# A change to a kernel

A Trainium2 kernel in raw Bass. Each change is traced through the code before it is run; then its result is given, and at the end why.

## The inputs

From the reference program:

~~~python
D_MODEL = 1024
BATCH = 1
SEQ = 1024
DEPTH = 1
MIX_WIDTH = D_MODEL
ATT_WIDTH = MIX_WIDTH // 2
POOL_WIDTH = MIX_WIDTH - ATT_WIDTH
HEAD_DIM = 64
N_Q_HEADS = ATT_WIDTH // HEAD_DIM
N_KV_HEADS = 2
Q_PER_KV = N_Q_HEADS // N_KV_HEADS
KV_WIDTH = N_KV_HEADS * HEAD_DIM
Q_BLOCK = 128
GRID_W = 64
AXIS_ROPE_DIM = HEAD_DIM // 2
ROPE_THETA = 10000.0
POOL_WINDOWS = (2, 4, 8, 16)
N_POOL_GROUPS = len(POOL_WINDOWS)
POOL_GROUP_DIM = POOL_WIDTH // N_POOL_GROUPS
IN_PROJ_WIDTH = ATT_WIDTH + 2 * KV_WIDTH + POOL_WIDTH
D_FF = 2816
CONV_W = 3
N_MOD = 6
EPS = 1e-6
CTX_LEN = 256
W_CONV = 512
W_FNO = 512
N_FGROUPS = 4
N_HEADS = 8
W_ATTN = N_HEADS * HEAD_DIM
WIN_H = 8
WIN_W = 16
Q_BLOCK_W = 16
K_BLOCK_W = 2 * WIN_W
N_BRANCH = 3
NEG_INF = -1e30
D_IN = 4 * W_CONV + 2 * W_FNO + 4 * W_ATTN + N_BRANCH * D_MODEL
KV_LO = 4 * W_CONV + 2 * W_FNO + W_ATTN
KV_HI = KV_LO + 2 * W_ATTN
_drawn_inputs = setup_inputs
def setup_inputs(seed=0):
    out = dict(first_inputs(seed))
    for name, value in second_inputs(seed + 1).items():
        if name != "x":
            out[name + "_2"] = value
    return out
def setup_inputs(seed=0):
    import zlib
    import numpy as np
    out = dict(_drawn_inputs(seed))
    spreads = {}
    factors = {'b_ada': 5.099,
     'norm1_g': 8.0,
     'q_norm_g': 8.0,
     'k_norm_g': 8.0,
     'pool_scale': 2.876,
     'norm2_g': 8.0,
     'conv_b': 8.0,
     'ctx_2': 6.136,
     'c_ctx_2': 2.859,
     'norm_g_2': 3.98,
     'b_ada_2': 8.0,
     'b_in_2': 8.0,
     'b_conv_2': 64.0,
     'rpb_2': 200.0}
    for name, (base, spread) in spreads.items():
        noise = np.random.default_rng([zlib.crc32(name.encode()), seed]).standard_normal(out[name].shape)
        drawn = base * np.exp(spread * noise) if base else spread * noise
        out[name] = __import__('jax').numpy.asarray(drawn.astype(out[name].dtype))
    for name, factor in factors.items():
        out[name] = (out[name] * factor).astype(out[name].dtype)
    return out
~~~

## The kernel

This version passes the check below. Parts that the changes do not touch are left out, as marked.

~~~python
import math
from contextlib import ExitStack, contextmanager
import numpy as np
import concourse.bass as bass
from concourse import mybir
F32 = mybir.dt.float32
F32R = mybir.dt.float32r
ACT = mybir.ActivationFunctionType
ALU = mybir.AluOpType
AX = mybir.AxisListType
P = 128
D = 1024
T = 1024
KD = D // P
TT = T // P
HALF = 512
HD = 64
# ... lines 18 to 21 left out
POOL_W = (2, 4, 8, 16)
GRID = 64
ROWS = T // GRID
CTX = 256
KH, KW, QW = 8, 32, 16
NLOC = 12 * KW
NB = GRID // QW
# ... lines 29 to 31 left out
KCS = [min(max(n * QW - 8, 0), GRID - KW) for n in range(NB)]
KIND = [0, 1, 1, 2]
SCALE = HD ** -0.5
NKEY = NLOC + CTX
NCH = 4 * NB + 2
# ... lines 37 to 63 left out
N_ATT2 = _n
N_F = N_ATT2 + 16
# ... lines 66 to 84 left out
        self.eng, self.sem, self.done, self.before = eng, sem, 0, 0
# ... lines 86 to 97 left out
        self.before, self.done = 0, first + count * each
def build(nc, A, out):
    ctx = ExitStack()
    with ctx:
        BASE = 16512
        def at(name, kb, shape, dt=F32):
            return nc.alloc_sbuf_tensor_at(name, shape, dt, offset=BASE + int(kb * 1024))
        def sem(name):
            return ctx.enter_context(nc.semaphore(name))
        XT = at("XT", 0, [P, KD, T])
        QN = at("QN", 0, [P, 4, T])
        KN = at("KN", 16, [P, T])
# ... lines 110 to 112 left out
        QST = [at(f"QST{s}", 24 + 4 * s, [P, NQ, P], F32R) for s in range(2)]
        HH = at("HH", 32, [P, KD, T], F32R)
        HL = at("HL", 64, [P, KD, T], F32R)
        SQ = [at(f"SQ{s}", 64 + 4 * s, [P, T]) for s in range(2)]
# ... lines 117 to 127 left out
        SQS = at("SQS", 72, [P, T])
# ... lines 129 to 138 left out
        UP = at("UP", 128, [P, T + 2 * PAD])
        WINS = [at("WIN0", 132.5, [P, T + 2 * PAD]), at("WIN1", 137, [P, T + 2 * PAD])]
        GH = at("GH", 96, [P, 8, T], F32R)
        GL = at("GL", 128, [P, 8, T], F32R)
        CX = at("CX", 152, [P, KD, CTX])
# ... lines 144 to 154 stand in the diff
        K2L = at("K2L", 142, [P, 2, T + CTX], F32R)
        Q2S = at("Q2S", 184, [P, 2, T], F32R)
        K2H = at("K2H", 192, [P, 2, T], F32R)
        CBF = at("CBF", 96, [P, 4, T])
# ... lines 159 to 167 left out
        CBL = at("CBL", 96, [P, 4, T], F32R)
        CBH = at("CBH", 112, [P, 4, T], F32R)
        S = at("S", 0, [P, KD, T])
# ... lines 171 to 182 left out
        EV = [at(f"EV{s}", 184 + 4 * s, [P, T]) for s in range(2)]
# ... lines 184 to 203 left out
        NBI = at("NBI", small + 1.4375, [P, 8])
        SUM = at("SUM", small + 1.46875, [P, 8])
        RC = at("RC", small + 1.5, [P, 8])
# ... lines 207 to 213 left out
        ident, one, eps, zero = con("ident", P), con("one", 1), con("eps", 1), con("zero", 1)
        acc = ctx.enter_context(nc.psum_tensor("acc", [P, 2, T], F32))
        turn = ctx.enter_context(nc.psum_tensor("turn", [P, T], F32))
        bank6 = ctx.enter_context(nc.psum_tensor("bank6", [P, HALF], F32))
        bank7 = ctx.enter_context(nc.psum_tensor("bank7", [P, HALF], F32))
# ... lines 219 to 227 left out
        acc_done, acc_read, post_done = sem("acc_done"), sem("acc_read"), sem("post_done")
# ... lines 229 to 248 left out
        silu_done = sem("silu_done")
        cx_in, csq_ready, cstat_done, csd_ready, crs_ready, crb_done = (
# ... lines 251 to 260 stand in the diff
        cbh_ready, cbl_ready = sem("cbh_ready"), sem("cbl_ready")
        dft_in, fold_ready, chan_done, vw_ready, seq_done, sb_ready, y_ready, brh_ready = (
            sem("dft_in"), sem("fold_ready"), sem("chan_done"), sem("vw_ready"), sem("seq_done"), sem("sb_ready"),
            sem("y_ready"), sem("brh_ready"))
# ... lines 265 to 275 left out
        def _(sp):
            def load_w(n, slot, name, index, k, first=False):
                if not first:
                    sp.wait_ge(w_split, n - 1)
                sp.dma_start(WF[slot][:, 0:k, :], A[name][index, :, :].rearrange("p (k n) -> p k n", n=P)
                             if isinstance(index, int) else
                             A[name][bass.ds(index, 1), :, :].rearrange("a p (k n) -> (a p) k n", n=P)
                             ).then_inc(w_in[slot], 16)
# ... lines 284 to 288 left out
            w8 = 0
# ... lines 290 to 329 left out
            with sp.Fori(1, 4) as it:
                for s in range(2):
                    src = A["ada"][bass.ds(it * 2 + (16 + s), 1), :, :].rearrange("a p i -> (a p) i")
# ... lines 333 to 383 left out
            sp.wait_ge(post_done, N_ATT2)
            sp.dma_start(out.rearrange("k p t -> p k t"), XT[:, :, :]).then_inc(x_saved, 16)
            load_w(N_ATT2 + 3, 1, "w8", w8 + 3, KD)
# ... lines 387 to 414 stand in the diff
            def gate_weights(n0, w8, w4):
                with sp.Fori(0, KD) as it:
                    load_w(it * 2 + n0, 0, "w8", it + w8, KD)
# ... lines 418 to 440 left out
        def _(pool):
# ... lines 442 to 455 left out
            def stack_queries(it, s, step, done=None):
# ... lines 457 to 460 left out
                else:
# ... lines 462 to 465 left out
                    dst = QST[s % 2][64:128, :, :].rearrange("p (i j) q -> p i j q", j=2)[:, :, b, :]
# ... lines 467 to 500 left out
            for g, gk in enumerate(GROUPS):
# ... lines 502 to 504 left out
                with pool.Fori(0, 4) as it:
                    for s in range(2):
# ... lines 507 to 513 stand in the diff
                split_w(N_ATT2 + n, n % 2, KD)
            normalise2(0, 0)
            def attend2(it, last):
# ... lines 517 to 529 left out
        def _(pe):
# ... lines 531 to 612 left out
            def gemm(n, slot, hi, lo, k_n=KD, context=None, last_chunk=None):
                pe.wait_ge(w_split, n + 1)
                if not isinstance(n, int) or n >= 2:
                    pe.wait_ge(acc_read, n - 1)
                if context is not None:
                    context_gemm(context, slot, k_n)
                for k in range(k_n):
                    if k == k_n - 1 and last_chunk is not None:
                        pe.wait_ge(post_done, last_chunk)
                    for w, x in ((WH, hi), (WH, lo), (WL, hi)):
                        for c in range(2):
                            last = pe.matmul(acc[:, slot, HALF * c:HALF * c + HALF], w[slot][:, k, :],
                                             x[:, k, HALF * c:HALF * c + HALF],
                                             start=(k == 0 and w is WH and x is hi), stop=(k == k_n - 1 and w is WL))
                last.then_inc(acc_done, 1)
# ... lines 628 to 779 left out
            pe.wait_ge(cxn_ready, 1)
# ... lines 781 to 793 stand in the diff
                j, half, c = u // 8 % 2, u // 4 % 2, u % NB
                a = acc[:, u % 2, :]
# ... lines 796 to 798 left out
                if isinstance(it, int) and it == 0 and u < 2:
                    pe.wait_ge(acc_read, N_ATT2 + 4)
                else:
# ... lines 802 to 809 stand in the diff
            def piece(n, slot, ks):
                if 0 in ks:
                    pe.wait_ge(w_split, n + 1)
                for k in ks:
                    for w, x in ((WH, HH), (WH, HL), (WL, HH)):
                        for c in range(2):
                            mm = pe.matmul(turn[:, HALF * c:HALF * c + HALF], w[slot][:, k, :],
                                           x[:, k, HALF * c:HALF * c + HALF],
                                           start=(k == 0 and w is WH and x is HH), stop=(k == KD - 1 and w is WL))
                if KD - 1 in ks:
                    mm.then_inc(acc_done, 1)
# ... lines 821 to 827 stand in the diff
                    if u == 2:
                        pe.wait_ge(c2_read, it * 2 + 3)
                    piece(n, 0, range(4 * u - 8, 4 * u - 4))
                elif u in (4, 5, 6, 7):
                    if u == 4:
                        pe.wait_ge(acc_read, n + 1)
                    piece(n + 1, 1, range(2 * u - 8, 2 * u - 6))
                elif u == 8:
                    pe.wait_ge(acc_read, n + 2)
                    pe.wait_ge(w_split, n + 3)
                    context_gemm(turn, 0)
                elif u in (9, 10, 11):
                    if u == 9:
                        pe.wait_ge(c2_read, it * 2 + 4)
                    piece(n + 2, 0, (range(0, 4), range(4, 6), range(6, 8))[u - 9])
                elif u == 12:
                    pe.wait_ge(acc_read, n + 3)
# ... lines 845 to 910 stand in the diff
            gemm(N_ATT2 + 2, 0, HH, HL, context=bank6)
            gemm(N_ATT2 + 3, 1, HH, HL)
            pe.wait_ge(acc_read, N_ATT2 + 3)
# ... lines 914 to 919 stand in the diff
                attend2(it, False)
            attend2(3, True)
            pe.wait_ge(exp2_done, 64)
            pe.wait_ge(o2_ready, 65)
            COS_T, SIN_T = DFT[:, 0:4 * HALF], DFT[:, 4 * HALF:8 * HALF]
            COS_C, SIN_C = DFT[:, 8 * HALF:8 * HALF + P], DFT[:, 8 * HALF + P:8 * HALF + 2 * P]
            SIGNS = DFT[0:1, 8 * HALF + 2 * P:NDFT]
            def channels(it):
                pe.wait_ge(dft_in, 16)
                pe.wait_ge(fold_ready, it + 1)
                pe.wait_ge(y_ready, it * 2 + 1)
                for f, c, o in ((FE, COS_C, 0), (FO, SIN_C, HALF)):
                    for t in range(4):
                        pe.matmul(turn[:, o + P * t:o + P * t + P], f[:, P * t:P * t + P], c, start=True, stop=True)
                pe.matmul(bank6[0:1, 0:P], FE[:, HALF:HALF + 1], COS_C, start=True, stop=True)
                pe.matmul(bank6[:, P:P + 1], COS_C, ALT[:, 2:3], start=True, stop=True).then_inc(chan_done, 1)
            def tokens(it):
                pe.wait_ge(vw_ready, it * 2 + 2)
                for t in range(4):
                    pe.matmul(bank7[:, :], VW[:, t, :], COS_T[:, HALF * t:HALF * t + HALF], start=(t == 0), stop=False)
                pe.matmul(bank7[:, :], VROW[0:1, :], SIGNS, start=False, stop=True)
# ... lines 941 to 955 stand in the diff
                    gemm(it * 2 + n0, 0, HH, HL)
# ... lines 957 to 969 left out
        def _(act):
# ... lines 971 to 1019 left out
            for n in range(N_OUT1):
# ... lines 1021 to 1024 left out
                src, slot = acc[:, n % 2, :], n % 2
# ... lines 1026 to 1050 left out
            act.activation(QSD[:, :, :], bank6[:, 64:64 + TT * NQ].rearrange("p (t h) -> p t h", h=NQ), ACT.Sqrt, bias=eps,
                           scale=1.0 / HD).then_inc(qsd_ready, 1)
            act.wait_ge(cond_in, 64)
            act.activation(C1B[:, :], C1B[:, :], ACT.Silu).then_inc(cond_ready, 1)
            def stack_queries(it, s):
# ... lines 1056 to 1061 left out
                for b in range(2):
                    dst = QST[s % 2][0:64, :, :].rearrange("p (i j) q -> p i j q", j=2)[:, :, b, :]
                    act.activation(dst, QH[64 * b:64 * b + 64, :, :].bitcast(F32), ACT.Copy).then_inc(qst_act, 1)
            def exponents(it, u):
                act.wait_ge(nb_ready, it * 16 + (u + 1))
                act.activation(EX[u % 4][:, :], acc[:, u % 2, :], ACT.Exp, bias=NBI[:, u % 2:u % 2 + 1],
                               scale=-1.0, accum_out=SUM[:, u % 2:u % 2 + 1]).then_inc(exp_done, 1)
# ... lines 1069 to 1139 left out
            for g, gk in enumerate(GROUPS):
# ... lines 1141 to 1144 left out
                if g == 2:
                    act.wait_ge(cstat_done, 1)
                    act.activation(SD2[:, :], bank6[:, 16:18], ACT.Sqrt, bias=eps, scale=1.0 / D).then_inc(csd_ready, 1)
                with act.Fori(1, gk) as it:
                    gated_chunk(g, it)
                if g == 2:
# ... lines 1151 to 1155 left out
                    act.activation(HCH[:, :, :], CX[:, :, :], ACT.Copy).then_inc(hch_ready, 1)
                if g == 2:
                    squares(2, N_DOWN[g])
            modulate_by_halves(2, lambda k: MOD2[:, k, 0:1])
# ... lines 1160 to 1166 stand in the diff
                for half in range(2):
                    dst = Q2[:, HALF * half:HALF * half + HALF].rearrange("p (n r c) -> p n r c", n=NB, c=QW)
                    ins = act.activation(dst, src[:, HALF * half:HALF * half + HALF].rearrange("p (r n c) -> p n r c", n=NB, c=QW),
# ... lines 1170 to 1182 stand in the diff
                src = K2[HD * j:HD * j + HD, :]
                act.activation(K2H[HD * b:HD * b + HD, j, :], src[:, 0:T], ACT.Copy)
# ... lines 1185 to 1209 stand in the diff
            def next_pair(it, u):
                n, p = it * 4 + (N_ATT2 + 4), it + 1
                if u == 1:
                    act.wait_ge(c2_done, p * 2 + 1)
                    act.wait_ge(k2_split, p * 4)
                    context_keys(p, turn)
                elif u == 3:
                    act.wait_ge(acc_done, n + 1)
                    act.activation(SUM[:, 2:3], eps, ACT.Copy)
                    keys(p, turn[:, :])
                elif u in (5, 6):
                    if u == 5:
                        act.wait_ge(scores2_done, it * 16 + 8)
                        act.wait_ge(acc_read, n + 1)
                    keys_high(0, u - 5)
                elif u == 7:
                    act.wait_ge(acc_done, n + 2)
                    act.wait_ge(q2_split, p * 2)
                    queries(p, turn)
                elif u == 8:
                    act.wait_ge(c2_done, p * 2 + 2)
                    context_values(p, turn)
                elif u == 9:
                    act.wait_ge(acc_read, n + 2)
                    queries_high(0)
                elif u == 11:
                    act.wait_ge(acc_done, n + 3)
# ... lines 1237 to 1243 stand in the diff
                        act.wait_ge(scores2_done, it * 16 + 16)
                    keys_high(1, u - 13)
                elif u == 15:
# ... lines 1247 to 1264 stand in the diff
            keys(0, acc[:, 0, :])
            act.wait_ge(c2_done, 1)
            context_keys(0, bank7)
            act.wait_ge(acc_done, n + 2)
            queries(0, acc[:, 1, :])
            act.wait_ge(c2_read, 1)
# ... lines 1271 to 1277 left out
            act.wait_ge(acc_done, n + 3)
            local_values(0, acc[:, 0, :])
            keys_high(1, 0)
            keys_high(1, 1)
# ... lines 1282 to 1294 stand in the diff
                act.activation(VW[:, :, :], turn[:, :].rearrange("p (c d) -> p c d", d=P), ACT.Copy).then_inc(vw_ready, 1)
                act.activation(VROW[0:1, :], bank6[0:1, 0:P], ACT.Copy)
                act.activation(ALT[:, 3:4], bank6[:, P:P + 1], ACT.Copy).then_inc(vw_ready, 1)
            def tokens(it):
                act.wait_ge(seq_done, it + 1)
# ... lines 1300 to 1321 stand in the diff
                    n = it * 2 + n0
                    evac_wait(n)
                    act.activation(EV[0][:, :], acc[:, 0, :], ACT.Sigmoid, bias=b_in(it + b0)).then_inc(acc_read, 1)
                    evac_wait(n + 1)
                    act.activation(EV[1][:, :], acc[:, 1, :], ACT.Copy).then_inc(acc_read, 1)
                    if last:
                        act.wait_ge(sums_ready, it + 1)
                        act.activation(SH[:, bass.ds(it, 1), :], S[:, bass.ds(it, 1), :], ACT.Copy).then_inc(sh_ready, 1)
# ... lines 1330 to 1344 left out
        def _(dve):
            steps = Steps(dve, dve_step)
            def link(ins):
                steps.did(ins)
                steps.settle()
# ... lines 1350 to 1399 left out
            def modulation(w, cond, out):
                ins = dve.scalar_tensor_tensor(out=w, in0=w, scalar=1.0, in1=cond[:, :], op0=ALU.mult, op1=ALU.mult, accum_out=out)
                ins.then_inc(ada_used, 1)
            for k in range(1, KD):
                dve.wait_ge(sq_ready, k + 1)
                ins = dve.tensor_tensor(SQ1[:, 0, :], SQ1[:, 0, :], SQ1[:, k, :], ALU.add)
# ... lines 1406 to 1684 left out
            for g, gk in enumerate(GROUPS):
# ... lines 1686 to 1698 left out
                if g == 2:
# ... lines 1700 to 1702 left out
                    dve.wait_ge(hch_ready, 1)
                    dve.tensor_tensor(HCL[:, :, :], CX[:, :, :], HCH[:, :, :].bitcast(F32), ALU.subtract).then_inc(hcl_ready, 1)
# ... lines 1705 to 1716 stand in the diff
            def gather2(it, u):
                j, half, c = u // 8, u // 4 % 2, u % NB
                if u == 0:
                    dve.wait_ge(acc_read, it * 4 + (N_ATT2 + 4))
# ... lines 1721 to 1728 stand in the diff
                dve.tensor_tensor(K2L[rows, j, 0:T], src[:, 0:T], K2H[hi, j, :].bitcast(F32), ALU.subtract)
                dve.tensor_tensor(K2L[rows, j, T:], src[:, T:], KC2H[hi, j, :].bitcast(F32), ALU.subtract).then_inc(k2_split, 1)
# ... lines 1731 to 1734 left out
            def attend2(it, last):
                for u in range(16):
                    if u < 15 or not last:
# ... lines 1738 to 1747 stand in the diff
                        if u in (7, 8):
                            keys_low(it + 1, 0, u - 7)
# ... lines 1750 to 1753 left out
                gather2(it, 15)
            keys_low(0, 0, 0)
# ... lines 1756 to 1761 stand in the diff
            invert_sums2(0, 0)
            with steps.loop(3, 16) as it:
                attend2(it, False)
            attend2(3, True)
# ... lines 1766 to 1777 stand in the diff
                steps.did(dve.tensor_copy(FE[:, 0:HALF + 1:HALF], u[:, 0:HALF + 1:HALF]))
                pairs = u[:, :].rearrange("p (t a) -> p a t", a=2)
                link(dve.tensor_reduce(ALT[:, 0:2], pairs, AX.X, ALU.add))
                dve.tensor_tensor(ALT[:, 2:3], ALT[:, 0:1], ALT[:, 1:2], ALU.subtract).then_inc(fold_ready, 1)
            def unfold(it):
# ... lines 1783 to 1785 left out
                dve.tensor_tensor(y[:, HALF + 1:T], bank7[:, HALF - 1:0:-1], SB[:, HALF - 1:0:-1], ALU.add).then_inc(y_ready, 1)
# ... lines 1787 to 1789 left out
                dve.wait_ge(acc_read, it * 2 + (N_F + 2))
                dve.tensor_tensor(CV[1][:, :], y[:, :], EV[1][:, :], ALU.mult).then_inc(y_ready, 1)
                dve.wait_ge(brh_ready, it + 1)
                dve.tensor_tensor(BRL[:, block_of(it), :], CV[1][:, :], BRH[:, block_of(it), :].bitcast(F32), ALU.subtract
# ... lines 1794 to 1799 stand in the diff
            unfold(3)
            with dve.Fori(0, KD) as it:
                dve.wait_ge(acc_read, it * 2 + (N_GF + 2))
                dve.tensor_tensor(S[:, bass.ds(it, 1), :], EV[0][:, :], EV[1][:, :], ALU.mult).then_inc(post_done, 2)
            def gates(n0, last=False):
                with steps.loop(KD, 1) as it:
# ... lines 1806 to 1808 left out
                    if last:
                        dve.tensor_tensor(s, s, CV[0][:, :], ALU.add).then_inc(sums_ready, 1)
# ... lines 1811 to 1862 left out
def layout(x):
# ... lines 1864 to 1918 left out
    ang = pos[d // 32] * inv[d % 16][:, None]
    rope = np.stack([np.cos(ang), np.sin(ang)]).astype(np.float32)
# ... lines 1921 to 1931 stand in the diff
            dc = np.clip(kc[None] - qc[:, None] + QW - 1, 0, 2 * QW - 2)
            bias[:, :, 3 * half + kind] = np.where(ok[None], f["rpb_2"][0][:, dr, dc], np.float32(NEG))
# ... lines 1934 to 1936 left out
    rows = lambda m: m.reshape(4, P, HALF).transpose(1, 0, 2).reshape(P, -1)
# ... lines 1938 to 1959 left out
~~~

## The check

Each version is built for the chip and then run in the instruction-level simulator with its race detector on. The run must end, and the outputs must be finite and agree with the reference within bounds. A version can fail by a data race, a semaphore race, a deadlock, NaN or inf, wrong values, a read of memory that it has not written, or a refusal by the build. The simulator fills memory that was never written with NaN and refuses most reads of bytes that still belong to an earlier tile.

## Change 1, to the kernel above

~~~diff
--- before.py
+++ after.py
@@ -144,11 +144,14 @@
         SQC = at("SQC", 120, [P, KD, CTX])
         HCH = at("HCH", 120, [P, KD, CTX], F32R)
         HCL = at("HCL", 152, [P, KD, CTX], F32R)
-        BIAS = [at(f"BIAS{half}", 4.5 * half, [P, 3, NLOC]) for half in range(2)]
-        VT2 = at("VT2", 9, [P, NB * ROWS * KW + CTX])
-        VTOK2 = at("VTOK2", 18, [P, 2, NCH, HD])
-        PT2 = [at("PT20", 27, [P, NKEY]), at("PT21", 117, [P, NKEY])]
-        EX2 = [at(f"EX2{s}", kb, [P, NKEY]) for s, kb in enumerate((112, 114.5, 29.5, 135))]
+        BIAS = at("BIAS", 0, [P, 3, NLOC])
+        V2 = at("V2", 4.5, [P, T + CTX])
+        VTOK2 = at("VTOK2", 9.5, [P, 2, NCH, P], F32R)
+        PT2H = [at(f"PT2H{s}", kb, [P, NKEY], F32R) for s, kb in enumerate((27.5, 117))]
+        PT2L = [at(f"PT2L{s}", kb, [P, HALF], F32R) for s, kb in enumerate((30, 135))]
+        PT2M = [at(f"PT2M{s}", kb, [P, P], F32R) for s, kb in enumerate((119.5, 137))]
+        EX2 = [at(f"EX2{s}", kb, [P, NKEY]) for s, kb in enumerate((112, 114.5))]
+        O2 = at("O2", 137.5, [HD, P])
         K2 = at("K2", 128, [P, T + CTX])
         KC2H = at("KC2H", 133, [P, 2, CTX], F32R)
         Q2 = at("Q2", 138, [P, T])
@@ -251,10 +254,11 @@
             sem("cx_in"), sem("csq_ready"), sem("cstat_done"), sem("csd_ready"), sem("crs_ready"), sem("crb_done"))
         cxn_ready, ch_ready, hch_ready, hcl_ready = sem("cxn_ready"), sem("ch_ready"), sem("hch_ready"), sem("hcl_ready")
         x_saved, x_back = sem("x_saved"), sem("x_back")
-        bias_in = [sem("bias_in0"), sem("bias_in1")]
+        bias_in = [sem(f"bias_in{kind}") for kind in range(3)]
         q2_hi, q2_split, k2_hi, k2_split = sem("q2_hi"), sem("q2_split"), sem("k2_hi"), sem("k2_split")
         vt2_done, vtok2_ready = sem("vt2_done"), sem("vtok2_ready")
         c2_done, c2_read = sem("c2_done"), sem("c2_read")
+        vtok2_low, pt2_low, o2_half, gated2 = sem("vtok2_low"), sem("pt2_low"), sem("o2_half"), sem("gated2")
         scores2_done, nb2_ready, exp2_done, exn2_ready, pt2_done, pt2_ready, pv2_done, o2_ready = (
             sem("scores2_done"), sem("nb2_ready"), sem("exp2_done"), sem("exn2_ready"), sem("pt2_done"), sem("pt2_ready"),
             sem("pv2_done"), sem("o2_ready"))
@@ -387,28 +391,29 @@
             sp.wait_ge(x_saved, 16)
             sp.wait_ge(xn_ready, chunk_base(3))
             def load_bias(it, i):
-                head, half = i // 2, i % 2
-                if not isinstance(it, int) or i >= 2:
-                    sp.wait_ge(nb2_ready, it * 16 + 4 * (i - 1))
-                src = (A["bias"][2 * it + head] if isinstance(it, int) else
-                       A["bias"][bass.ds(it * 2 + head, 1), :, :, :].rearrange("a p k n -> (a p) k n"))
-                sp.dma_start(BIAS[half][:, :, :], src[:, 3 * half:3 * half + 3, :]).then_inc(bias_in[half], 16)
-            for i in range(2):
-                load_bias(0, i)
+                for kind, used in enumerate((1, 3, 4)):
+                    if not isinstance(it, int) or i > 0:
+                        sp.wait_ge(nb2_ready, it * 16 + (4 * i - 4 + used))
+                    c = 3 * (i % 2) + kind
+                    src = (A["bias"][2 * it + i // 2] if isinstance(it, int) else
+                           A["bias"][bass.ds(it * 2 + i // 2, 1), :, :, :].rearrange("a p k n -> (a p) k n"))
+                    sp.dma_start(BIAS[:, kind, :], src[:, c, :]).then_inc(bias_in[kind], 16)
+            load_bias(0, 0)
             for s in range(2):
                 load_w(N_ATT2 + 4 + s, s, "w8", w8 + 4 + s, KD)
             with sp.Fori(0, 3) as it:
                 for i in range(4):
                     load_w(it * 4 + (N_ATT2 + 6 + i), i % 2, "w8", it * 4 + (w8 + 6 + i), KD)
-                    load_bias(it, i + 2)
+                    load_bias(it, i + 1)
+            load_bias(3, 1)
             load_bias(3, 2)
             load_bias(3, 3)
             w8 += 16
-            sp.wait_ge(nb2_ready, 64)
-            sp.wait_ge(pt2_done, 129)
+            for s in range(2):
+                load_w(N_F + 2 + s, s, "w8", w8 + 2 + s, KD)
             sp.wait_ge(pv2_done, 64)
             sp.dma_start(DFT[:, :], A["dft"]).then_inc(dft_in, 16)
-            with sp.Fori(1, 4) as it:
+            with sp.Fori(2, 4) as it:
                 for s in range(2):
                     load_w(it * 2 + (N_F + s), s, "w8", it * 2 + (w8 + s), KD)
             w8 += 8
@@ -507,7 +512,7 @@
                         split_w(it * 2 + (N_DOWN[g] + s), s, gk)
             def normalise2(u0, u):
                 pool.wait_ge(rc_ready, u0 + (64 + u + 1))
-                x, r = EX2[u % 4], RC[:, u % 2:u % 2 + 1]
+                x, r = EX2[u % 2], RC[:, u % 2:u % 2 + 1]
                 pool.tensor_tensor(x[:, 0:FEW], x[:, 0:FEW], r.to_broadcast([P, FEW]), ALU.mult).then_inc(exn2_ready, 1)
                 pool.tensor_scalar(x[:, FEW:], x[:, FEW:], r, 1.0, ALU.mult, ALU.mult).then_inc(exn2_ready, 1)
             for n in range(5):
@@ -781,13 +786,13 @@
             def turn_values(p, j):
                 pe.transpose(turn[:, 0:P], ident, ident)
                 for c in range(NCH - 2):
-                    mm = pe.transpose(turn[:, HD * c:HD * c + HD], VT2[HD * j:HD * j + HD, P * c:P * c + P],
+                    t = 4 * GRID * (c % 4) + 4 * KCS[c // 4]
+                    mm = pe.transpose(turn[:, HD * c:HD * c + HD], V2[HD * j:HD * j + HD, t:t + P],
                                       ident[HD * j:HD * j + HD, HD * j:HD * j + HD])
                 mm.then_inc(vt2_done, 1)
             def turn_context(j):
-                for c in range(NCH - 2, NCH):
-                    at = P + HD * c - 768
-                    mm = pe.transpose(bank7[:, at:at + HD], VT2[HD * j:HD * j + HD, P * c:P * c + P],
+                for c in range(2):
+                    mm = pe.transpose(bank7[:, 3 * P + HD * c:3 * P + HD * c + HD], V2[HD * j:HD * j + HD, T + P * c:T + P * c + P],
                                       ident[HD * j:HD * j + HD, HD * j:HD * j + HD])
                 return mm
             def scores2(it, u):
@@ -802,8 +807,8 @@
                     pe.wait_ge(exp2_done, it * 16 + (u - 1))
                 q = Q2S[:, j, HALF * half + P * c:HALF * half + P * c + P]
                 for part in (K2H, K2L):
-                    rows = part[:, j, 0:T].rearrange("p (r c) -> p r c", c=GRID)
-                    pe.matmul(a[:, P:P + NLOC], q, rows[:, 4 * half:4 * half + 12, KCS[c]:KCS[c] + KW],
+                    rows = part[:, j, 0:T].rearrange("p (b x) -> p b x", x=4 * GRID)
+                    pe.matmul(a[:, P:P + NLOC], q, rows[:, half:half + 3, 4 * KCS[c]:4 * KCS[c] + P],
                               start=(part is K2H), stop=(part is K2L))
                 pe.matmul(a[:, HALF:HALF + CTX], q, KC2H[:, j, :], start=True, stop=False)
                 pe.matmul(a[:, HALF:HALF + CTX], q, K2L[:, j, T:], start=False, stop=True).then_inc(scores2_done, 1)
@@ -821,7 +826,7 @@
             def next_pair(it, u):
                 n = it * 4 + (N_ATT2 + 4)
                 if u == 1:
-                    pe.wait_ge(vtok2_ready, it * 4 + 4)
+                    pe.wait_ge(vtok2_low, it * 4 + 4)
                     pe.wait_ge(w_split, n + 1)
                     context_gemm(turn, 0)
                 elif u in (2, 3):
@@ -845,66 +850,66 @@
                     turn_values(it + 1, 0)
                 elif u in (13, 14):
                     if u == 13:
-                        pe.wait_ge(vtok2_ready, it * 4 + 6)
+                        pe.wait_ge(vtok2_low, it * 4 + 6)
                     piece(n + 3, 1, (range(0, 4), range(4, 6))[u - 13])
+            def first_of_f(u):
+                if u in range(1, 8):
+                    if u == 1:
+                        pe.wait_ge(vtok2_low, 16)
+                    piece(N_F, 0, (0, 1) if u == 1 else (u,))
+                elif u in range(9, 16):
+                    if u == 9:
+                        pe.wait_ge(acc_read, N_F + 1)
+                    piece(N_F + 1, 1, (0, 1) if u == 9 else (u - 8,))
             def turn_first(it, u):
                 pe.wait_ge(exn2_ready, it * 32 + (2 * u + 2))
                 if u > 0:
-                    pe.wait_ge(pt2_ready, it * 32 + (2 * u - 1))
+                    pe.wait_ge(pt2_low, it * 32 + (2 * u - 1))
                 for k in range(4):
-                    mm = pe.transpose(bank6[:, P * k:P * k + P], EX2[u % 4][:, P * k:P * k + P], ident)
+                    mm = pe.transpose(bank6[:, P * k:P * k + P], EX2[u % 2][:, P * k:P * k + P], ident)
                 mm.then_inc(pt2_done, 1)
-            def turn_last(it, u, bank, context=None):
-                if bank is bank7:
-                    pe.wait_ge(o2_ready, it * 16 + (u + 1))
-                else:
-                    pe.wait_ge(pt2_ready, it * 32 + 2 * u)
-                mm = pe.transpose(bank[:, 0:P], EX2[u % 4][:, HALF:NKEY], ident)
+            def turn_last(it, u, context=None):
+                pe.wait_ge(o2_ready, it * 16 + (u + 1))
+                mm = pe.transpose(bank7[:, 0:P], EX2[u % 2][:, HALF:NKEY], ident)
                 if context is not None:
                     mm = turn_context(context)
                 mm.then_inc(pt2_done, 1)
-            def values2(it, u):
+            def values2(it, u, last):
                 j, half, c = u // 8, u // 4 % 2, u % NB
-                if u == 0:
-                    pe.wait_ge(vtok2_ready, it * 4 + 3)
-                if u == 8:
-                    pe.wait_ge(vtok2_ready, it * 4 + 4)
-                pe.wait_ge(pt2_ready, it * 32 + (2 * u + 2))
+                if u in (0, 8) or u == 12 and not last:
+                    pe.wait_ge(vtok2_low, it * 4 + {0: 3, 8: 4, 12: 5}[u])
+                pe.wait_ge(pt2_low, it * 32 + (2 * u + 2))
                 for k in range(NKEY // P):
                     kc = 4 * c + half + k if k < 3 else 4 * NB + k - 3
-                    mm = pe.matmul(bank7[0:HD, P:2 * P], VTOK2[:, j, kc, :], PT2[u % 2][:, P * k:P * k + P],
-                                   start=(k == 0), stop=(k == NKEY // P - 1))
+                    low = PT2L[u % 2][:, P * k:P * k + P] if k < 4 else PT2M[u % 2][:, :]
+                    for x in (PT2H[u % 2][:, P * k:P * k + P], low):
+                        mm = pe.matmul(bank7[:, P:2 * P], VTOK2[:, j, kc, :], x,
+                                       start=(k == 0 and x is not low), stop=(k == NKEY // P - 1 and x is low))
                 mm.then_inc(pv2_done, 1)
             def attend2(it, last):
                 for u in range(16):
                     if u < 14 or not last:
                         scores2(it, u + 2)
                     turn_first(it, u)
-                    if last and u > 0:
-                        if u == 1:
-                            pe.wait_ge(vtok2_ready, it * 4 + 4)
-                        turn_last(it, u, turn)
                     if u > 0:
-                        if u == 13 and not last:
-                            pe.wait_ge(vtok2_ready, it * 4 + 5)
-                        if last:
-                            pe.wait_ge(o2_ready, it * 16 + u)
-                        values2(it, u - 1)
+                        values2(it, u - 1, last)
                     if u == 0:
                         pe.wait_ge(acc_read, it * 4 + (N_ATT2 + 4))
-                        pe.wait_ge(vtok2_ready, it * 4 + 2)
                         turn_values(it, 1)
-                        turn_last(it, u, bank7, context=1)
-                    elif not last and u < 15:
-                        next_pair(it, u)
-                        turn_last(it, u, bank7, context=0 if u == 12 else None)
-                    elif not last:
-                        piece(it * 4 + (N_ATT2 + 7), 1, (6,))
-                        turn_last(it, u, bank7)
-                        piece(it * 4 + (N_ATT2 + 7), 1, (7,))
-                if last:
-                    pe.wait_ge(o2_ready, it * 16 + 16)
-                values2(it, 15)
+                        turn_last(it, u, context=1)
+                    elif u == 15:
+                        n = N_F + 1 if last else it * 4 + (N_ATT2 + 7)
+                        if not last:
+                            piece(n, 1, (6,))
+                        turn_last(it, u)
+                        piece(n, 1, (7,))
+                    else:
+                        if last:
+                            first_of_f(u)
+                        else:
+                            next_pair(it, u)
+                        turn_last(it, u, context=0 if u == 12 and not last else None)
+                values2(it, 15, last)
             pe.wait_ge(hcl_ready, 1)
             halves_pair(N_ATT2, 2, context=bank7)
             pe.wait_ge(xn_ready, chunk_base(3))
@@ -914,6 +919,7 @@
             pe.wait_ge(c2_read, 2)
             turn_values(0, 0)
             turn_context(0).then_inc(pt2_done, 1)
+            pe.wait_ge(vtok2_low, 2)
             scores2(0, 0)
             scores2(0, 1)
             with pe.Fori(0, 3) as it:
@@ -941,15 +947,13 @@
                 for t in range(4):
                     mm = pe.matmul(bank6[:, :], VW[:, 4 + t, :], SIN_T[:, HALF * t:HALF * t + HALF], start=(t == 0), stop=(t == 3))
                 mm.then_inc(seq_done, 1)
-            gemm(N_F, 0, HH, HL)
-            gemm(N_F + 1, 1, HH, HL)
-            channels(0)
-            with pe.Fori(1, 4) as it:
-                n = it * 2 + N_F
+            with pe.Fori(0, 3) as it:
+                n = it * 2 + (N_F + 2)
                 gemm(n, 0, HH, HL)
-                tokens(it - 1)
+                channels(it)
                 gemm(n + 1, 1, HH, HL)
-                channels(it)
+                tokens(it)
+            channels(3)
             tokens(3)
             def gates(n0, hi, lo, sem_, value):
                 with pe.Fori(0, KD) as it:
@@ -1160,7 +1164,9 @@
             def b_in(j):
                 return vec("b_in_2", j)
             def keys(p, src):
-                act.activation(K2[:, 0:T], src, ACT.Identity, bias=b_in(p + 28)).then_inc(acc_read, 1)
+                act.activation(K2[:, 0:T].rearrange("p (b c r) -> p b c r", c=GRID, r=4),
+                               src.rearrange("p (b r c) -> p b c r", c=GRID, r=4), ACT.Identity, bias=b_in(p + 28)
+                               ).then_inc(acc_read, 1)
             def context_keys(p, src):
                 act.activation(K2[:, T:], src[:, 0:CTX], ACT.Identity, bias=b_in(p + 28)).then_inc(c2_read, 1)
             def queries(p, src):
@@ -1170,13 +1176,11 @@
                                          ACT.Identity, bias=column_at(BQ8, p), scale=-SCALE)
                 ins.then_inc(acc_read, 1)
             def context_values(p, src):
-                act.activation(VT2[:, NB * HALF:], src[:, 0:CTX], ACT.Identity, bias=b_in(p + 32)).then_inc(c2_read, 1)
+                act.activation(V2[:, T:], src[:, 0:CTX], ACT.Identity, bias=b_in(p + 32)).then_inc(c2_read, 1)
             def local_values(p, src):
-                v = src.rearrange("p (r c) -> p r c", c=GRID)
-                for b in range(NB):
-                    dst = VT2[:, HALF * b:HALF * b + HALF].rearrange("p (r c) -> p r c", c=KW)
-                    ins = act.activation(dst, v[:, :, KCS[b]:KCS[b] + KW], ACT.Identity, bias=b_in(p + 32))
-                ins.then_inc(acc_read, 1)
+                act.activation(V2[:, 0:T].rearrange("p (b c r) -> p b c r", c=GRID, r=4),
+                               src.rearrange("p (b r c) -> p b c r", c=GRID, r=4), ACT.Identity, bias=b_in(p + 32)
+                               ).then_inc(acc_read, 1)
             def branch_gate(p, src):
                 act.activation(CBF[:, block_of(p), :], src, ACT.Silu, bias=b_in(p + 36)).then_inc(acc_read, 1)
             def keys_high(j, b):
@@ -1185,25 +1189,24 @@
                 act.activation(KC2H[HD * b:HD * b + HD, j, :], src[:, T:], ACT.Copy).then_inc(k2_hi, 1)
             def queries_high(j):
                 act.activation(Q2S[0:HD, j, :], Q2[HD * j:HD * j + HD, :], ACT.Copy).then_inc(q2_hi, 1)
+            def context_by_key(p, j):
+                act.activation(VTOK2[:, j, NCH - 2:, 0:HD], bank7[:, 3 * P:].rearrange("p (c d) -> p c d", d=HD), ACT.Copy
+                               ).then_inc(vtok2_ready, 1)
             def values_by_key(p, j):
-                if isinstance(p, int) and j == 0:
-                    act.wait_ge(pt2_done, 1)
-                act.activation(VTOK2[:, j, NCH - 2:, :], bank7[:, 3 * P:].rearrange("p (c d) -> p c d", d=HD), ACT.Copy
-                               ).then_inc(vtok2_ready, 1)
                 act.wait_ge(vt2_done, p * 2 + (j + 1))
-                act.activation(VTOK2[:, j, 0:NCH - 2, :], turn[:, :].rearrange("p (c d) -> p c d", d=HD), ACT.Copy
+                act.activation(VTOK2[:, j, 0:NCH - 2, 0:HD], turn[:, :].rearrange("p (c d) -> p c d", d=HD), ACT.Copy
                                ).then_inc(vtok2_ready, 1)
             def turned_first(it, u):
                 act.wait_ge(pt2_done, it * 32 + (2 * u + 2))
                 if u >= 2:
                     act.wait_ge(pv2_done, it * 16 + (u - 1))
-                act.activation(PT2[u % 2][:, 0:HALF], bank6[:, :], ACT.Copy).then_inc(pt2_ready, 1)
-            def turned_last(it, u, bank):
+                act.activation(PT2H[u % 2][:, 0:HALF], bank6[:, :], ACT.Copy).then_inc(pt2_ready, 1)
+            def turned_last(it, u):
                 act.wait_ge(pt2_done, it * 32 + (2 * u + 3))
-                act.activation(PT2[u % 2][:, HALF:NKEY], bank[:, 0:P], ACT.Copy).then_inc(pt2_ready, 1)
+                act.activation(PT2H[u % 2][:, HALF:NKEY], bank7[:, 0:P], ACT.Copy).then_inc(pt2_ready, 1)
             def exponents2(it, u):
                 act.wait_ge(nb2_ready, it * 16 + (u + 1))
-                act.activation(EX2[u % 4][:, :], acc[:, u % 2, P:P + NKEY], ACT.Exp, bias=NBI[:, u % 2:u % 2 + 1], scale=-1.0,
+                act.activation(EX2[u % 2][:, :], acc[:, u % 2, P:P + NKEY], ACT.Exp, bias=NBI[:, u % 2:u % 2 + 1], scale=-1.0,
                                accum_out=SUM[:, u % 2:u % 2 + 1]).then_inc(exp2_done, 1)
             def column_at(x, c):
                 return x[:, c:c + 1] if isinstance(c, int) else x[:, bass.ds(c, 1)]
@@ -1237,7 +1240,6 @@
                     act.activation(SUM[:, 3:4], eps, ACT.Copy)
                     local_values(p, turn[:, :])
                 elif u == 12:
-                    act.wait_ge(pv2_done, it * 16 + 8)
                     values_by_key(p, 0)
                 elif u in (13, 14):
                     if u == 13:
@@ -1247,18 +1249,30 @@
                     queries_high(1)
                     act.wait_ge(acc_done, n + 4)
                     branch_gate(p, turn[:, :])
+            def first_of_f(u):
+                if u == 8:
+                    act.wait_ge(acc_done, N_F + 1)
+                    act.wait_ge(scores2_done, 56)
+                    act.activation(EV[0][:, :], turn[:, :], ACT.Identity, bias=b_in(16)).then_inc(acc_read, 1)
+                elif u == 15:
+                    act.wait_ge(acc_done, N_F + 2)
+                    act.activation(EV[1][:, :], turn[:, :], ACT.Silu, bias=b_in(20)).then_inc(acc_read, 1)
             def attend2(it, last):
                 for u in range(16):
                     turned_first(it, u)
-                    if last and u > 0:
-                        turned_last(it, u, turn)
+                    turned_last(it, u)
+                    if u == 0:
+                        context_by_key(it, 1)
+                    elif u == 12 and not last:
+                        act.wait_ge(pv2_done, it * 16 + 8)
+                        context_by_key(it + 1, 0)
                     if u < 14 or not last:
                         exponents2(it, u + 2)
-                    if not last or u == 0:
-                        turned_last(it, u, bank7)
                     if u == 0:
                         values_by_key(it, 1)
-                    elif not last:
+                    elif last:
+                        first_of_f(u)
+                    else:
                         next_pair(it, u)
             n = N_ATT2
             act.wait_ge(acc_done, n + 1)
@@ -1282,13 +1296,15 @@
             queries_high(1)
             act.wait_ge(acc_done, n + 4)
             branch_gate(0, acc[:, 1, :])
+            act.wait_ge(pt2_done, 1)
+            context_by_key(0, 0)
             values_by_key(0, 0)
             exponents2(0, 0)
             exponents2(0, 1)
             with act.Fori(0, 3) as it:
                 attend2(it, False)
             attend2(3, True)
-            act.wait_ge(o2_ready, 65)
+            act.wait_ge(gated2, 64)
             act.activation(CBH[:, :, :], CBF[:, :, :], ACT.Copy).then_inc(cbh_ready, 1)
             def channels(it):
                 act.wait_ge(chan_done, it + 1)
@@ -1300,22 +1316,16 @@
                 act.activation(SB[:, :], bank6[:, :], ACT.Copy).then_inc(sb_ready, 1)
                 act.wait_ge(y_ready, it * 2 + 3)
                 act.activation(BRH[:, block_of(it), :], CV[1][:, :], ACT.Copy).then_inc(brh_ready, 1)
-            def project(it):
+            with act.Fori(1, 4) as it:
                 n = it * 2 + N_F
                 act.wait_ge(acc_done, n + 1)
-                if isinstance(it, int):
-                    act.wait_ge(post_done, N_F)
-                else:
-                    act.wait_ge(fold_ready, it)
+                act.wait_ge(fold_ready, it)
                 act.activation(EV[0][:, :], acc[:, 0, :], ACT.Identity, bias=b_in(it + 16)).then_inc(acc_read, 1)
-                if not isinstance(it, int):
-                    tokens(it - 1)
+                channels(it - 1)
+                tokens(it - 1)
                 evac_wait(n + 1)
                 act.activation(EV[1][:, :], acc[:, 1, :], ACT.Silu, bias=b_in(it + 20)).then_inc(acc_read, 1)
-                channels(it)
-            project(0)
-            with act.Fori(1, 4) as it:
-                project(it)
+            channels(3)
             tokens(3)
             def gates(n0, b0, last=False):
                 with act.Fori(0, KD) as it:
@@ -1705,12 +1715,27 @@
                 residual_tiles(N_DOWN[g], ffn_gate, 2 if g == 2 else None)
             normed_by_halves(2, N_DOWN[2] + KD - 1, ffn_gate, lambda k: A3[:, k, 0:1], lambda k: MOD2[:, k, 0:1])
             def largest2(it, u):
-                g, c, a = u // 4, u % NB, acc[:, u % 2, :]
-                if c == 0:
-                    dve.wait_ge(bias_in[g % 2], it * 32 + (16 * (g // 2) + 16))
+                c, a = u % NB, acc[:, u % 2, :]
+                if c != 2:
+                    dve.wait_ge(bias_in[KIND[c]], it * 64 + (16 * (u // 4) + 16))
                 dve.wait_ge(scores2_done, it * 16 + (u + 1))
-                link(dve.tensor_tensor(a[:, P:P + NLOC], a[:, P:P + NLOC], BIAS[g % 2][:, KIND[c], :], ALU.subtract))
+                link(dve.tensor_tensor(a[:, P:P + NLOC], a[:, P:P + NLOC], BIAS[:, KIND[c], :], ALU.subtract))
                 dve.tensor_reduce(NBI[:, u % 2:u % 2 + 1], a[:, P:P + NKEY], AX.X, ALU.min).then_inc(nb2_ready, 1)
+            def low_first(it, u):
+                dve.wait_ge(pt2_ready, it * 32 + (2 * u + 1))
+                dve.tensor_tensor(PT2L[u % 2][:, :], bank6[:, :], PT2H[u % 2][:, 0:HALF].bitcast(F32), ALU.subtract
+                                  ).then_inc(pt2_low, 1)
+            def low_last(it, u):
+                dve.wait_ge(pt2_ready, it * 32 + (2 * u + 2))
+                dve.tensor_tensor(PT2M[u % 2][:, :], bank7[:, 0:P], PT2H[u % 2][:, HALF:NKEY].bitcast(F32), ALU.subtract
+                                  ).then_inc(pt2_low, 1)
+            def values_low(p, j):
+                dve.wait_ge(vtok2_ready, p * 4 + (2 * j + 1))
+                dve.tensor_tensor(VTOK2[:, j, NCH - 2:, HD:P], bank7[:, 3 * P:].rearrange("p (c d) -> p c d", d=HD),
+                                  VTOK2[:, j, NCH - 2:, 0:HD].bitcast(F32), ALU.subtract).then_inc(vtok2_low, 1)
+                dve.wait_ge(vtok2_ready, p * 4 + (2 * j + 2))
+                dve.tensor_tensor(VTOK2[:, j, 0:NCH - 2, HD:P], turn[:, :].rearrange("p (c d) -> p c d", d=HD),
+                                  VTOK2[:, j, 0:NCH - 2, 0:HD].bitcast(F32), ALU.subtract).then_inc(vtok2_low, 1)
             def invert_sums2(it, u):
                 dve.wait_ge(exp2_done, it * 16 + (u + 1))
                 dve.reciprocal(RC[:, u % 2:u % 2 + 1], SUM[:, u % 2:u % 2 + 1]).then_inc(rc_ready, 1)
@@ -1721,8 +1746,11 @@
                 dve.wait_ge(pv2_done, it * 16 + (u + 1))
                 branch = CBF[HD * j:HD * j + HD, block_of(it), :].rearrange("p a t -> p (a t)")
                 grid = branch[:, HALF * half:HALF * half + HALF].rearrange("p (r c) -> p r c", c=GRID)[:, :, QW * c:QW * c + QW]
-                dve.tensor_tensor(grid, bank7[0:HD, P:2 * P].rearrange("p (r c) -> p r c", c=QW), grid, ALU.mult
-                                  ).then_inc(o2_ready, 1)
+                dve.tensor_copy(O2[:, :], bank7[HD:P, P:2 * P]).then_inc(o2_half, 1)
+                dve.wait_ge(o2_half, it * 16 + (u + 1))
+                dve.tensor_tensor(O2[:, :], O2[:, :], bank7[0:HD, P:2 * P], ALU.add).then_inc(o2_ready, 1)
+                dve.wait_ge(o2_ready, it * 16 + (u + 2))
+                dve.tensor_tensor(grid, O2[:, :].rearrange("p (r c) -> p r c", c=QW), grid, ALU.mult).then_inc(gated2, 1)
             def keys_low(p, j, b):
                 dve.wait_ge(k2_hi, p * 4 + (2 * j + b + 1))
                 src, rows, hi = K2[HD * j:HD * j + HD, :], slice(HD * b, HD * b + HD), slice(HD * b, HD * b + HD)
@@ -1738,10 +1766,19 @@
                         invert_sums2(it, u + 1)
                     if u < 14 or not last:
                         largest2(it, u + 2)
+                    low_first(it, u)
                     if u > 0:
                         gather2(it, u - 1)
                     if u == 0:
+                        dve.wait_ge(vtok2_ready, it * 4 + 3)
+                    elif u == 12 and not last:
+                        dve.wait_ge(vtok2_ready, it * 4 + 5)
+                    low_last(it, u)
+                    if u == 0:
+                        values_low(it, 1)
                         keys_low(it, 1, 1)
+                    if u == 12 and not last:
+                        values_low(it + 1, 0)
                     if u == 1:
                         queries_low(it, 1)
                     if not last:
@@ -1756,6 +1793,7 @@
             keys_low(0, 0, 1)
             queries_low(0, 0)
             keys_low(0, 1, 0)
+            values_low(0, 0)
             dve.tensor_copy(MX[:, 6:7], eps).then_inc(o2_ready, 1)
             largest2(0, 0)
             largest2(0, 1)
@@ -1766,12 +1804,11 @@
             dve.wait_ge(o2_ready, 65)
             dve.tensor_copy(MX[:, 6:7], eps).then_inc(post_done, 16)
             dve.wait_ge(post_done, N_F)
-            dve.wait_ge(cbh_ready, 1)
-            dve.tensor_tensor(CBL[:, :, :], CBF[:, :, :], CBH[:, :, :].bitcast(F32), ALU.subtract).then_inc(cbl_ready, 1)
-            dve.wait_ge(dft_in, 16)
             dve.tensor_copy(FO[:, 0:1], zero).then_inc(y_ready, 1)
             def fold(it):
                 n, u = it * 2 + N_F, EV[0]
+                if not isinstance(it, int):
+                    dve.wait_ge(chan_done, it)
                 dve.wait_ge(acc_read, n + 1)
                 steps.did(dve.tensor_tensor(FE[:, 1:HALF], u[:, 1:HALF], u[:, T - 1:HALF:-1], ALU.add))
                 steps.did(dve.tensor_tensor(FO[:, 1:HALF], u[:, 1:HALF], u[:, T - 1:HALF:-1], ALU.subtract))
@@ -1794,6 +1831,8 @@
                                   ).then_inc(post_done, 2)
                 dve.wait_ge(post_done, it * 2 + (N_F + 2))
             fold(0)
+            dve.wait_ge(cbh_ready, 1)
+            dve.tensor_tensor(CBL[:, :, :], CBF[:, :, :], CBH[:, :, :].bitcast(F32), ALU.subtract).then_inc(cbl_ready, 1)
             with steps.loop(3, 5) as it:
                 fold(it + 1)
                 unfold(it)
@@ -1921,11 +1960,11 @@
     query, key = np.arange(P), np.arange(NLOC)
     bias = np.full((NQ, P, 6, NLOC), NEG, np.float32)
     for half in range(2):
-        qr, kr = 8 * half + query // QW, 4 * half + key // KW
+        qr, kr = 8 * half + query // QW, 4 * half + 4 * (key // P) + key % 4
         r0 = np.clip(qr - KH // 2, 0, ROWS - KH)
         row_ok = (kr[None] >= r0[:, None]) & (kr[None] < r0[:, None] + KH)
         for kind, b in enumerate((0, 1, 3)):
-            qc, kc = QW * b + query % QW, KCS[b] + key % KW
+            qc, kc = QW * b + query % QW, KCS[b] + key % P // 4
             c0 = np.clip(qc - QW // 2, 0, GRID - QW)
             ok = row_ok & (kc[None] >= c0[:, None]) & (kc[None] < c0[:, None] + QW)
             dr = np.clip(kr[None] - qr[:, None] + KH - 1, 0, 2 * KH - 2)
~~~

### Trace

1. Hunks in order.
   - SBUF: BIAS becomes one buffer; V2, VTOK2 (128 wide, F32R), PT2H/PT2L/PT2M, two EX2 and O2 are new or changed.
   - Semaphores: three bias_in, plus vtok2_low, pt2_low, o2_half, gated2.
   - SP: bias loads go per kind; N_F+2 and N_F+3 weights load early; the DFT load waits only on pv2_done 64.
   - Pool: EX2[u % 2].
   - PE: V2 transposes, key order (b, c, r), two-part values2, first_of_f in `turn`, and a new F loop.
   - ACT: key layout, context_by_key, PT2H, first_of_f, CBH after gated2, new F loop.
   - DVE: largest2, low_first, low_last, values_low, a three-step gather2, moved CBL, and a chan_done wait in fold.
   - Host: bias key order.

2. Space, in KiB. BIAS 3·384·4 B = 4.5, so 0 to 4.5. V2 1280·4 B = 5, to 9.5. VTOK2 2·18·128·4 B = 18, to 27.5. PT2H0 2.5, to 30; PT2L0 2, to 32, where HH starts. EX2 112 to 117, PT2H1 to 119.5, PT2M0 to 120. K2 128 to 133, KC2H to 135, PT2L1 to 137, PT2M1 to 137.5, O2 to 138, where Q2 starts. Nothing overlaps among these.

3. Key order. K2 and V2 store key 256b + 4c + r. A slice at 4·KCS of 128 elements holds 32 columns × 4 rows. The host has `4 * (key // P) + key % 4` and `key % P // 4`, which agree. Chunk 4c + half + k of VTOK2 is block c, row block half + k, which agrees with `t`. Values split as high in columns 0:64 and low in 64:128, so bank7 rows 0:64 and 64:128 sum to the result, as gather2 adds them.

4. Bias reuse. Kind 0 is last used by unit 1 of a group, kind 1 by unit 3 and kind 2 by unit 4, matching `used`. Group g of pair it waits for 64·it + 16·g + 16, and four loads per pair and kind give that. Could SP stall? load_bias(0, 3) follows load_w(N_ATT2+8), which needs w_split N_ATT2+7. PE is done with that weight slot at u = 3, while the bias is needed at u = 10. It closes on those counts.

5. bank6 and bank7. turn_first(u) waits pt2_low 2u−1, which is low_first(u−1). turn_last(u) waits o2_ready u+1, the add of gather2(u−1), which stands after low_last(u−1) on DVE. values2(u−1) waits pt2_low 2u. At u = 0 and 12 values2 also waits vtok2_low +3 or +5, so both context readers have left bank7. DVE waits vtok2_ready before low_last, keeping it off ACT's context read. No conflict here.

6. EX2 with two slots: exponents2(u+2) stands after turned_last(u), whose pt2_done follows the last transpose of EX2[u % 2]. Closed.

7. gather2: does O2 get read stale? o2_half it·16+u+1 gates the add, and o2_ready it·16+u+2 gates the product (it starts from the one earlier increment). For j = 1 the product takes O2 at partition 0 and CBF at partition 64, both SBUF. The Trainium skill's VectorE page says the compiler back end refuses different start partitions and describes a hang condition. But the kernel that passes already has keys_low(0, 0, 1), with K2 at partition 0 and K2H at 64, so this build accepts that form. It is a hardware risk rather than the forecast.

8. Deadlock inside a pair. ACT turned_last(u) now stands before exponents2(u+2) and next_pair(u). PE turn_last(u) needs next_pair(u)'s waits, which name ACT results of earlier u: c2_read from u = 1 at u = 2 and from 8 at 9, acc_read from u = 3 at u = 4, from 7 at 8, and from 11 at 12. At u = 13 vtok2_low it·4+6 comes from u = 12. In the last pair, PE u = 9 needs acc_read N_F+1 from ACT u = 8. All advance. Pool's split lines are left out.

9. EV over Q2S. EV0 is 184 to 188 (Q2S j = 0) and EV1 188 to 192 (j = 1). EV0 is written after scores2_done 56, the eighth scores of pair 3. EV1 is written after exponents2(3, 15), which needed nb2_ready 64 and hence all 64 scores. Both are ordered.

10. Hand-over of `turn`. piece(N_F+1) fills `turn` and ends at PE u = 15. ACT then reads it: `act.wait_ge(acc_done, N_F + 2)`, `act.activation(EV[1][:, :], turn[:, :], ACT.Silu, ...).then_inc(acc_read, 1)`, giving acc_read N_F+2. The next PE writer of `turn` is channels(0). Which wait gives PE acc_read N_F+2?
   - After attend2(3, True) PE waits exp2_done 64 and o2_ready 65. Exponents stand before the read on ACT, and o2_ready is DVE's.
   - gemm(N_F+2, 0) waits w_split N_F+3 and acc_read n−1 = N_F+1. That value is met at ACT u = 8.
   - channels(0) waits dft_in 16 (SP after pv2_done 64), fold_ready 1 and y_ready 1.

11. Could fold_ready 1 carry the order through DVE? fold(0) waits `acc_read, n + 1` = N_F+1, again the u = 8 value. It skips chan_done, since it is an int. The last ACT event DVE took before it is pt2_ready 128 from turned_last(3, 15), which stands before the Silu on ACT. The old code had `dve.wait_ge(cbh_ready, 1)` ahead of fold(0), and the CBH copy follows the Silu on ACT. The change moved this wait behind fold(0), so that route is gone. y_ready 1 also comes before it.

12. The first PE wait for acc_read N_F+2 is in gemm(N_F+3), which comes after channels(0). The PE matmul write of `turn` and the ACT read of `turn` are therefore unordered. The gemm in between takes time but makes no order. The Trainium skill's PSUM page asks for a semaphore guard per bank × quadrant between engines.

13. Later trips: channels(1) stands after tokens(0), which waits vw_ready 2, so `turn` has been evacuated. bank6 is covered by y_ready 3, after sb_ready 1. ACT at it = 1 reads chan_done 1 and seq_done 1, both reachable, and DVE fold(1) waits chan_done 1 before rewriting FE. No cycle. CBH at 112 waits gated2 64, past all EX2 and PT2H1 use.

14. Weighing: arithmetic, space and progress hold. The one open access is channels(0) writing `turn` with only acc_read N_F+1 behind it, while ACT's read gives N_F+2. It holds on the wait graph whatever the timing, so a race detector that follows semaphores should report it. The remaining doubt is the unseen Pool split, or a detector that looks only at overlap in time. The forecast is a data race on `turn`.

Verdict before the run: it fails with a data race (chance of passing: 22 in 100).

### Result

The version failed with a data race.

~~~text
PsumBankConflict: PSUM bank conflict (core 0): PE WRITE(turn) and the earlier Activation READ(turn) both use PSUM bank 4, partitions 0-31, and nothing orders them: the earlier instruction is Activation instruction #785 and engine PE is only synchronized with Activation instructions through #784.
Prior Instruction I-9311 : ACT Activation wait:S[acc_done]>=108 out=[dt.float32@EV1_149_set:[[1024, 128], [1, 1024]]] in=[dt.float32@turn_set:[[1024, 128], [1, 1024]], dt.float32@VEC_154_set+296:[[366, 128], [1, 1]], 1, 0] func=ActivationFunctionType.Silu  update:S[acc_read]++1
Current Instruction I-7034 :  PE Matmult wait:S[y_ready]>=R[PE_tmp_7031] out=[dt.float32@turn_set:[[1024, 128], [1, 128]]] in=[dt.float32@DFT_118_set+4096:[[4864, 128], [1, 128]], dt.float32@FE_121_set:[[513, 128], [1, 128]]] start_tensor_calc=True stop_tensor_calc=True tile_size=(128, 128) tile_position=(0, 0) 
~~~

## Trying a fix

Steps 10 to 12 found this fault. The PE write is the `turn` matmul of `channels(0)`, waiting on `y_ready`. The earlier read, Activation #785, is the Silu into `EV1` after `acc_done` 108. PE is synchronized only through #784, so it needs `acc_read` N_F + 2 first.

~~~diff
--- before.py
+++ after.py
@@ -948,4 +948,5 @@
                     mm = pe.matmul(bank6[:, :], VW[:, 4 + t, :], SIN_T[:, HALF * t:HALF * t + HALF], start=(t == 0), stop=(t == 3))
                 mm.then_inc(seq_done, 1)
+            pe.wait_ge(acc_read, N_F + 2)
             with pe.Fori(0, 3) as it:
                 n = it * 2 + (N_F + 2)
~~~

The Silu itself raises `acc_read` to N_F + 2, so every later PE write of `turn` follows its read. No cycle arises: the Silu needs `acc_done` N_F + 2, which `piece` raises at u = 15, before the new wait. Later increments come after the counted ones. No space changes. The remaining risk is a second fault in the left-out placements of `FE` and `VW`, or in values not yet compared. Chance of passing: 82 in 100.

The patched version passed the check.

The pass confirms the fault: PE now takes the Silu's own increment before `channels(0)` writes `turn`; it was not run on a chip. The patch cures it but adds more order than needed. `gemm(N_F + 2, 0, ...)`, which writes `acc` slot 0, now waits for the Silu as well, so the two can no longer overlap. A wait inside `channels`, ahead of its first matmul, would order the same write without that.

## Why change 1 failed

A wait orders only what is ordered before the increments it counts; the message applies that to bank 4, partitions 0-31. Before the change the last ACT read of `turn` was a PT2 copy, and PE's wait on `pt2_ready` in `values2(3, 15)` covered it.

On a chip, the Trainium skill's PSUM page makes an overlapping TensorE write and ScalarE read of one bank and quadrant a collision with wrong data. Here 48 matmuls of 512 columns stand between them, so overlap is unlikely though unguarded (not run).

The trace in hindsight. The forecast was right. Steps 10 to 12 decided it; #784 fits step 11's last ordered ACT event, pt2_ready 128. Step 11 is false on the old code: "that route is gone". There the Silu of `project(0)` read `acc[:, 1, :]` and came after the CBH copy, so `cbh_ready` never ordered it; the read of `turn` is new. Step 7 closed on the accepted `keys_low` form; the patched version keeps those operands and passes, which settles the build and the simulator, not a chip. Its pass also settles the progress, space and reuse doubts of steps 2 to 9 and 13 for the simulator. Step 8 rested on left-out Pool splits, step 13 partly on left-out `unfold` lines.

To carry over. When a change moves an accumulation into a different PSUM tensor, find the next writer of each of its banks and check that some wait, direct or through another engine, orders it after the last read. A count that can be reached before that read does not.
